# A change to a kernel

A Trainium2 kernel in raw Bass. Each change is traced through the code before it is run; then its result is given, and at the end why.

## The inputs

From the reference program:

~~~python
D_MODEL = 1024
BATCH = 1
SEQ = 256
DEPTH = 2
CTX_LEN = 256
GRID_W = 64
N_MOD = 9
D_FF = 2816
NORM_EPS = 1e-6
RWKV_HEAD = 64
D_RWKV = 3 * D_MODEL // 4
RWKV_HEADS = D_RWKV // RWKV_HEAD
DECAY_RANK = 64
ICLR_RANK = 64
GATE_RANK = 128
DECAY_SCALE = 0.606531
GN_EPS = 64e-5
D_FOURIER = D_MODEL // 4
FOURIER_GROUPS = 4
FOURIER_GROUP = D_FOURIER // FOURIER_GROUPS
D_A_IN = 3 * D_RWKV + DECAY_RANK + ICLR_RANK + GATE_RANK
D_EVEN_IN = D_A_IN + D_FOURIER
D_MIX_EVEN = D_RWKV + D_FOURIER
D_CONV = 3 * D_MODEL // 4
CONV_WIDTH = 31
POOL_WIDTHS = (2, 4, 8, 16)
D_POOL = D_MODEL // 4
POOL_GROUP = D_POOL // len(POOL_WIDTHS)
D_ODD_IN = 2 * D_CONV + D_POOL
D_MIX_ODD = D_CONV + D_POOL
HEAD_DIM = 64
ATTN_GROUPS = ((128, 1), (512, 4), (2048, 16))
N_GROUPS = len(ATTN_GROUPS)
HEADS_PER_GROUP = 6
N_ATTN_HEADS = N_GROUPS * HEADS_PER_GROUP
ATTN_WIDTH = N_ATTN_HEADS * HEAD_DIM
ATTN_OUT_WIDTH = HEADS_PER_GROUP * HEAD_DIM
NUM_BUCKETS = 32
MAX_DISTANCE = 2048
def setup_inputs(seed=0):
    out = dict(first_inputs(seed))
    for name, value in second_inputs(seed + 1).items():
        if name != "x":
            out[name + "_2"] = value
    return out
def setup_inputs(seed=0):
    import zlib
    import numpy as np
    out = dict(_drawn_inputs(seed))
    spreads = {}
    factors = {'ctx': 3.959,
     'c_ctx': 5.756,
     'e_k_k': 7.526,
     'e_gn_w': 7.342,
     'e_gn_b': 28.0,
     'o_conv_b': 8.0,
     'o_cnorm_g': 6.131,
     'o_pool_scale': 4.365,
     'rel_bias_2': 8.0,
     'b_in_2': 8.0}
    for name, (base, spread) in spreads.items():
        noise = np.random.default_rng([zlib.crc32(name.encode()), seed]).standard_normal(out[name].shape)
        drawn = base * np.exp(spread * noise) if base else spread * noise
        out[name] = __import__('jax').numpy.asarray(drawn.astype(out[name].dtype))
    for name, factor in factors.items():
        out[name] = (out[name] * factor).astype(out[name].dtype)
    return out
~~~

## The kernel

This version passes the check below. Parts that the changes do not touch are left out, as marked.

~~~python
from contextlib import ExitStack, contextmanager
import numpy as np
import concourse.bass as bass
from concourse import mybir
F32 = mybir.dt.float32
ALU = mybir.AluOpType
ACT = mybir.ActivationFunctionType
AX_X = mybir.AxisListType.X
P = 128
D = 1024
KD = D // P
SEQ = 256
DFF = 2816
KF = DFF // P
RW = 768
KR = RW // P
NMOD = 9
DS = 0.606531
GN_EPS = 64e-5
CONVW = 31
POOLW = (2, 4, 8, 16)
HEADS = 6
GROUPS = ((128, 1), (512, 4), (2048, 16))
RET_H = 4
ALPHA = 4 ** 0.25
NEG = -1.0e30
RING = 4
SLOT = 2048
DOWN_SLOT = 11 * P
STREAM = [(f"ada{_l}", 36, 1, "cols", "ada_w", _l, 0) for _l in range(2)]
def _ffn(name, gate_up, up, down, l):
    return [(name + "_gu", 22, 1, "pair", gate_up, l, up), (name + "_down", 16, 2, "down", down, l, 0)]
STREAM += _ffn("f1_0", "ffn1_w_gu", DFF, "ffn1_w_down", 0)
STREAM += [("e_in", 11, 1, "cols", "e_w_in", 0, 0), ("e_out", 4, 1, "cols", "e_w_out", 0, 0)]
STREAM += _ffn("f2_0", "ffn2_w_gu", DFF, "ffn2_w_down", 0) + _ffn("f1_1", "ffn1_w_gu", DFF, "ffn1_w_down", 1)
STREAM += [("o_in", 6, 1, "pair", "o_w_in", 0, RW), ("o_q", 1, 1, "cols", "o_w_in", 0, 2 * RW),
           ("o_out", 4, 1, "cols", "o_w_out", 0, 0)]
STREAM += _ffn("f2_1", "ffn2_w_gu", DFF, "ffn2_w_down", 1)
for _l in range(2):
    STREAM += [(f"qk_a{_l}", 9, 1, "cols", "w_in_2", _l, 0), (f"v_a{_l}", 5, 1, "cols", "w_in_2", _l, 2304),
               (f"qk_r{_l}", 8, 1, "cols", "w_in_2", _l, 3456), (f"v_r{_l}", 8, 1, "cols", "w_in_2", _l, 5504),
               (f"g_r{_l}", 8, 1, "cols", "w_in_2", _l, 7552), (f"gate{_l}", 8, 1, "cols", "w_in_2", _l, 9600),
               (f"ap{_l}", 4, 1, "flat", "w_attn_proj_2", _l, 0), (f"rp{_l}", 8, 1, "tall", "w_ret_proj_2", _l, 0),
               (f"out{_l}", 4, 1, "cols", "w_out_2", _l, 0)]
    STREAM += _ffn(f"fx_{_l}", "w_ffn_gate_2", "w_ffn_up_2", "w_ffn_down_2", _l)
WEIGHTS = ("ada_w", "ffn1_w_gu", "ffn1_w_down", "ffn2_w_gu", "ffn2_w_down", "e_w_in", "e_w_out", "o_w_in", "o_w_out",
           "w_in_2", "w_attn_proj_2", "w_ret_proj_2", "w_out_2", "w_ffn_gate_2", "w_ffn_up_2", "w_ffn_down_2")
class Stage:
    pass
def place_stages():
    table, slot, group = {}, 0, 0
    for name, slots, per_group, cut, matrix, layer, col in STREAM:
        st = Stage()
        st.slots, st.per_group, st.cut, st.matrix, st.layer, st.col = slots, per_group, cut, matrix, layer, col
        st.first, st.group = slot, group
        table[name] = st
        slot, group = slot + slots, group + slots // per_group
    return table
ST = place_stages()
VEC = {}
_at = 0
for _name, _n in [("cc", 16), ("ada_b", 2 * 144), ("norm_g", 2 * 48), ("final_g", KD), ("mu", 20), ("w0", 12),
                  ("a0", 12), ("k_k", 6), ("k_a", 6), ("r_k", 6), ("gn_w", 6), ("gn_b", 6), ("conv_w", 6 * CONVW),
                  ("conv_b", 6), ("cnorm_g", 6), ("pool_scale", 2), ("b_in", 2 * 66), ("ln", 2 * 4 * KD),
                  ("eps6", 1), ("eps5", 1), ("gneps", 1)]:
    VEC[_name] = (_at, _n)
    _at += _n
NVEC = _at
class Steps:
    def __init__(self, known):
        self.known, self.found, self.count, self.open = known, {}, {}, {}
        self.sems = {}
    def step(self, name):
        engine = name.split(".")[0]
        assert name not in self.found, name
        self.count[engine] = self.count.get(engine, 0) + 1
        self.found[name] = [self.count[engine], 0]
        if engine in self.open:
            self.open[engine].append(name)
        return self.sems[engine], 1
    def past(self, name, i=0):
        if self.known is None:
            return self.sems[name.split(".")[0]], 1
        at, per = self.known[name]
        return self.sems[name.split(".")[0]], (at + per * i if per else at)
    @contextmanager
    def loop(self, eng, engine, turns):
        start = self.count.get(engine, 0)
        self.open[engine] = []
        with eng.Fori(0, turns) as i:
            yield i
        per = self.count.get(engine, 0) - start
        for name in self.open.pop(engine):
            self.found[name][1] = per
        self.count[engine] = start + per * turns
# ... lines 96 to 100 left out
        self.pos = (st.first + j) % RING
        self.turn = (st.first + j) // RING + i
        g = j // st.per_group
        self.group = st.group + g + (RING // st.per_group) * i
        self.par = (st.group + g) % 2
        self.opens = j % st.per_group == 0
        self.closes = j % st.per_group == st.per_group - 1
        self.half = j % st.per_group
        self.item = g + (RING // st.per_group) * i
def program(nc, A, known):
    S = Steps(known)
    step, past = S.step, S.past
    with ExitStack() as ctx:
        def sb(name, *shape):
            return ctx.enter_context(nc.sbuf_tensor(name, [P, *shape], F32))
        def sem(name):
            return ctx.enter_context(nc.semaphore(name))
        ring = sb("ring", RING, SLOT)
        h = sb("h", 2, KD, SEQ)
        y = sb("y", 2, KD, SEQ)
        vec = sb("vec", NVEC)
        mod = sb("mod", 2, NMOD, KD, 2)
        gain = sb("gain", 2, 3, KD, 2)
        gate = sb("gate", 2, 3, KD, 2)
        csil = sb("csil", KD, 2)
        ones = sb("ones", P)
        blk = sb("blk", P)
        ident = sb("ident", P)
        rs = sb("rs", 2, SEQ)
        sg = sb("sg", 2, 2 * SEQ)
        arena_floats = 36500
        arena = sb("arena", arena_floats)
        ps = ctx.enter_context(nc.psum_tensor("ps", [P, 8, 512], F32))
        cursor = [0]
        def take(*shape):
            n = int(np.prod(shape))
            ap = arena[:, cursor[0]:cursor[0] + n]
            cursor[0] += n
            assert cursor[0] <= arena_floats, (cursor[0], shape)
            letters = "abcde"[:len(shape)]
            if len(shape) > 1:
                ap = ap.rearrange(f"p ({' '.join(letters)}) -> p {' '.join(letters)}",
                                  **dict(zip(letters[1:], shape[1:])))
            return ap
        def V(name, k=0, n=1):
            at = VEC[name][0]
            if isinstance(k, int):
                return vec[:, at + k:at + k + n]
            return vec[:, bass.ds(k + at, n)]
        for e in ("pe", "dve", "act", "pool"):
            S.sems[e] = sem(f"{e}_step")
        landed = [sem(f"slot{k}_landed") for k in range(RING)]
        slots_used = sem("slots_used")
        psum_free = sem("psum_free")
        params_in = sem("params_in")
        even_in = sem("even_params_in")
        ups_in = sem("ups_in")
        pool_in = sem("pool_params_in")
# ... lines 159 to 163 left out
        def slots(eng, engine, name, peel=False):
            st = ST[name]
            full, rest = divmod(st.slots, RING)
            begin = 0
            if peel or full == 1:
                for j in range(RING):
                    s = Slot(st, 0, j)
                    s.key = f"{name}_p{j}"
                    yield s
                begin = 1
            if full - begin > 0:
                with S.loop(eng, engine, full - begin) as i:
                    for j in range(RING):
                        s = Slot(st, i + begin, j)
                        s.i, s.key = i, f"{name}_{j}"
                        yield s
            for j in range(rest):
                s = Slot(st, full, j)
                s.i, s.key = 0, f"{name}_r{j}"
                yield s
        def released(name):
            return ST[name].group + 2
        z_a = take(20, 2 * SEQ)
        z_f = take(2, 2 * SEQ)
        omu, hmu, omka = take(20), take(20), take(6)
        masks_at = cursor[0]
# ... lines 190 to 202 left out
        cursor[0] = big_at
# ... lines 204 to 229 left out
        cursor[0] = 0
# ... lines 231 to 239 left out
        pool_params = arena[:, pool_at:cursor[0]]
        CONV_PE = KR // 2
        cursor[0] = KF * 512
        taps = take(CONV_PE * CONVW, P)
        hid = arena[:, 0:KF * 512].rearrange("p (k s t) -> p k s t", k=KF, s=2)
        hid1 = arena[:, 0:KF * SEQ].rearrange("p (k s t) -> p k s t", k=KF, s=1)
        cursor[0] = 0
        qk_a = take(18, SEQ)
        v_a = take(2, 1280)
        qk_r = take(16, SEQ)
        v_r = take(2, 2048)
        g_r = take(16, SEQ)
        gates = take(16, SEQ)
# ... lines 253 to 258 left out
        cursor[0] = scratch_at
        rot_a, rot_b = take(2, SEQ), take(2, SEQ)
        cursor[0] = scratch_at
# ... lines 262 to 268 left out
        def seg2(bank, n=1):
            return ps[:, bank, :].rearrange("p (s t) -> p s t", s=2)
        dist_bias = pt_sb.rearrange("p a b -> p (a b)")[:, 0:512]
        strips = bass.AP(A["scratch"].tensor, 255, [[511, P], [P * 512, 18], [1, SEQ]])
        tile_done = sem("tile_done")
        LEVELS = 7
        ORDER = ((2, 3, 0, 1), (3, 2, 1, 0))
        QT = [(hd, qt) for hd in range(HEADS) for qt in range(2)]
        CONV_BANKS = (4, 1, 3)
        ADA_TURNS = 2 * ST["ada0"].slots // RING
        def landed_by(name, s):
            return 16 * (s.turn + 1) if name[:3] == "ada" else 32 * (s.turn + 1) - 16 * ADA_TURNS
        def adaln_slots(eng, engine, odd):
            for l in range(2):
                w = A["ada_w"][l].rearrange("(k p) m -> p k m", p=P)
                for s in slots(eng, engine, f"ada{l}", peel=(l == 0)):
                    if s.pos % 2 != odd:
                        continue
                    if not (isinstance(s.n, int) and s.n < RING):
                        eng.wait_ge(slots_used, s.n - (RING - 1))
                    eng.dma_start(ring[:, s.pos].rearrange("p (k m) -> p k m", k=KD),
                                  w[:, :, bass.ds(256 * s.l, 256)]).then_inc(landed[s.pos], 16)
        block = ctx.enter_context(nc.Block())
        @block.sync
        def _(sp):
            adaln_slots(sp, "sp", 0)
            for name, *_rest in STREAM[2:]:
                st = ST[name]
                w = A[st.matrix][st.layer].rearrange("(k p) m -> p k m", p=P)
                for s in slots(sp, "sp", name):
                    sp.wait_ge(slots_used, s.n - (RING - 1))
                    slot = ring[:, s.pos]
                    for q in range(2):
                        if st.cut == "cols":
                            dst = slot[:, q * 1024:(q + 1) * 1024].rearrange("p (k m) -> p k m", k=4)
                            src = w[:, 4 * q:4 * q + 4]
                            if name[:3] == "v_a" and s.key.endswith("r0"):
                                dst = slot.rearrange("p (k h m) -> p k h m", k=KD, h=2)[:, :, q]
                                src = w[:, :, st.col + 1024:st.col + 1152]
                            else:
                                src = src[:, :, bass.ds(st.col + 256 * s.l, 256)]
                        elif st.cut == "pair":
                            dst = slot.rearrange("p (k h m) -> p k h m", k=KD, h=2)[:, :, q]
                            src, col = w, q * st.col if isinstance(st.col, int) else 0
                            if q and not isinstance(st.col, int):
                                src = A[st.col][st.layer].rearrange("(k p) m -> p k m", p=P)
                            src = src[:, :, bass.ds(col + P * s.l, P)]
                        else:
                            k0, k1, at, width = {"down": ((0, 6), (6, 11)), "tall": ((0, 8), (8, 16)),
                                                 "flat": ((0, 2), (2, 3))}[st.cut][q] + \
                                {"down": (11 * s.half, P), "tall": (0, P), "flat": (0, 256)}[st.cut]
                            dst = slot[:, k0 * width:k1 * width].rearrange("p (k m) -> p k m", m=width)
                            src = w[:, at + k0:at + k1, bass.ds(width * s.item, width)]
                        sp.dma_start(dst, src).then_inc(landed[s.pos], 16)
            sp.wait_ge(*past("act.final"))
            sp.dma_start(A["out"], h[:, 0]).then_inc(out_done, 16)
            sp.wait_ge(out_done, 16)
        @block.gpsimd
        def _(pool):
            pool.dma_start(vec[:], A["vec"]).then_inc(params_in, 16)
            pool.dma_start(ones[:], A["mats"][0]).then_inc(params_in, 16)
            pool.dma_start(blk[:], A["mats"][1]).then_inc(params_in, 16)
            pool.dma_start(ident[:], A["mats"][2]).then_inc(params_in, 16)
            pool.dma_start(h[:], A["x"]).then_inc(params_in, 16)
            pool.wait_ge(psum_free, released("e_in"))
            pool.dma_start(masks, A["masks"]).then_inc(even_in, 16)
            pool.dma_start(dft, A["dft"]).then_inc(even_in, 16)
            nc.gpsimd.memset(shift_pad, 0.0).then_inc(*step("pool.pad_zero"))
            pool.dma_start(ups, A["ups"][0]).then_inc(ups_in, 16)
            with S.loop(pool, "pool", KR) as t:
                pool.wait_ge(*past("pe.up4", t))
                pool.dma_start(ups, A["ups"][bass.ds(t + 1, 1)][0]).then_inc(ups_in, 16)
                for d in range(2):
                    pool.wait_ge(*past(f"dve.kt{d}", t))
                    for hd in range(2):
                        own_rows = blk[:, 64 * hd:64 * hd + 1].to_broadcast([P, 512])
                        nc.gpsimd.tensor_tensor(bz[:, hd], bt, own_rows, ALU.mult)
                        last = nc.gpsimd.tensor_tensor(kz[:, hd], kt_, own_rows, ALU.mult)
                    last.then_inc(*step(f"pool.z{d}"))
                    for lev in range(LEVELS):
                        for hd in range(2):
                            if lev == 0:
                                pool.wait_ge(*past(f"dve.bmat{d}{hd}", t))
                            else:
                                pool.wait_ge(*past(f"pe.x{d}{lev - 1}{hd}", t))
                            if lev == 1:
                                pool.wait_ge(*past(f"dve.tt{d}0{hd}", t))
                            mask = level_mask[:, d, lev, :].unsqueeze(1).to_broadcast([P, 4, P])
                            nc.gpsimd.tensor_tensor(am[:, hd], bmat[:, hd, :, 0, :], mask,
                                                    ALU.mult).then_inc(*step(f"pool.am{d}{lev}{hd}"))
            pool.wait_ge(ups_in, 16 * (KR + 1))
            pool.wait_ge(psum_free, released("f1_1_gu"))
            pool.dma_start(rope, A["rope"]).then_inc(two_in, 16)
            pool.dma_start(decay, A["decay"]).then_inc(two_in, 16)
            pool.dma_start(sc_sb[0:32, 0, 0:512], A["onehot"]).then_inc(two_in, 16)
            pool.dma_start(sc_sb[0:32, 0, 512:530], A["rel_bias"]).then_inc(two_in, 16)
            pool.dma_start(sc_sb[0:18, 1, 0:512], A["distmask"]).then_inc(two_in, 16)
            at = VEC["conv_w"][0] + (KR - CONV_PE) * CONVW
            nc.gpsimd.tensor_tensor(taps[:, 0], ident[:], vec[:, at:at + 1].to_broadcast([P, P]), ALU.mult)
            with S.loop(pool, "pool", CONV_PE * CONVW - 1) as i:
                nc.gpsimd.tensor_tensor(taps[:, bass.ds(i + 1, 1)].rearrange("p a b -> p (a b)"), ident[:],
                                        vec[:, bass.ds(i + (at + 1), 1)].to_broadcast([P, P]), ALU.mult) \
                    .then_inc(*step("pool.tap"))
            pool.wait_ge(psum_free, released("o_in"))
            pool.dma_start(pool_params, A["pool_params"]).then_inc(pool_in, 16)
            for l in range(2):
                if l:
                    pool.wait_ge(psum_free, released("g_r0"))
                pool.dma_start(brow, A["brow"][l:l + 1, :].to_broadcast([P, 3328])).then_inc(brow_in, 16)
        @block.tensor
        def _(pe):
            mm = nc.tensor.matmul
            def linear(name, x, n, kts=KD, tiles=2, rows=P):
                st = ST[name]
                for s in slots(pe, "pe", name):
                    pe.wait_ge(landed[s.pos], landed_by(name, s))
                    if s.opens:
                        pe.wait_ge(psum_free, s.group + 1)
                    for m in range(tiles):
                        for k in range(kts):
                            w = ring[:, s.pos, (k * tiles + m) * P:(k * tiles + m + 1) * P]
                            if n == 2:
                                out, rhs_ = ps[:, 2 * s.par + m, 0:2], x(k)
                            elif n == SEQ:
                                out, rhs_ = ps[:, 2 * s.par + m, 0:SEQ], x(k + kts * s.half)
                            else:
                                out, rhs_ = seg2(2 * s.par + m), x(k + kts * s.half)
                            last = mm(out, w, rhs_, start=(k == 0 and s.opens), stop=(k == kts - 1 and s.closes))
                    last.then_inc(slots_used, 1)
            def linear_tok(name, x):
                for s in slots(pe, "pe", name):
                    pe.wait_ge(landed[s.pos], landed_by(name, s))
                    pe.wait_ge(psum_free, s.group + 1)
                    for tt in range(2):
                        for k in range(KD):
                            last = mm(ps[:, 2 * s.par + tt, 0:SEQ], x(k)[:, tt * P:(tt + 1) * P],
                                      ring[:, s.pos, k * 256:(k + 1) * 256], start=(k == 0), stop=(k == KD - 1))
                    last.then_inc(slots_used, 1)
            def sum_tiles(name, parts, out, ready):
                for k, part in enumerate(parts):
                    if ready(k):
                        pe.wait_ge(*past(ready(k)))
                    last = mm(out, ones[:], part, start=(k == 0), stop=(k == len(parts) - 1))
                last.then_inc(*step(f"pe.{name}"))
            def norm(name, segs):
                sum_tiles(f"{name}_sum", [y[:, 0:segs, k, :] for k in range(KD)],
                          seg2(4)[:, 0:segs], lambda k: f"act.{name}_sq{k // 4}" if k % 4 == 0 else None)
                pe.wait_ge(*past(f"act.{name}_y"))
            def ffn(name, x, n):
                linear(name + "_gu", x, n)
                pe.wait_ge(psum_free, released(name + "_down"))
                hx = (lambda k: hid[:, k]) if n == 512 else (lambda k: hid1[:, k, 0])
                linear(name + "_down", hx, n, kts=11, tiles=1)
            y2 = lambda k: y[:, :, k, :]
            y1 = lambda k: y[:, 0, k, :]
            h1 = lambda k: h[:, 0, k, :]
            pe.wait_ge(params_in, 80)
            pe.wait_ge(*past("act.csil"))
            linear("ada0", lambda k: csil[:, k, :], 2)
            linear("ada1", lambda k: csil[:, k, :], 2)
            norm("n0", 2)
            ffn("f1_0", y2, 512)
            norm("n1", 2)
            linear("e_in", y2, 512)
            pe.wait_ge(psum_free, released("e_out"))
            pe.wait_ge(even_in, 32)
            for c in range(4):
# ... lines 436 to 605 left out
            for l in range(2):
# ... lines 607 to 682 left out
                def layer_norm(name):
                    sum_tiles(f"{name}_mean", [h[:, 0, k] for k in range(KD)], ps[:, 4, 0:SEQ], lambda k: None)
                    sum_tiles(f"{name}_var", [h[:, 0, k] for k in range(KD)], ps[:, 5, 0:SEQ],
                              lambda k: f"act.{name}_sq" if k == 0 else None)
                    pe.wait_ge(*past(f"act.{name}_y"))
                pe.wait_ge(psum_free, released(f"fx_{l}_gu"))
                layer_norm(f"ln{l}0")
                ffn(f"fx_{l}", h1, SEQ)
                pe.wait_ge(psum_free, ST[f"fx_{l}_down"].group + 8 + 2)
                layer_norm(f"ln{l}1")
        @block.scalar
        def _(act):
            f = nc.scalar.activation
            def norm(name, before, segs, l, idx, final=False):
                act.wait_ge(psum_free, released(before))
                for q in range(2):
                    f(y[:, 0:segs, 4 * q:4 * q + 4, :], h[:, 0:segs, 4 * q:4 * q + 4, :], ACT.Square) \
                        .then_inc(*step(f"act.{name}_sq{q}"))
                act.wait_ge(*past(f"pe.{name}_sum"))
                f(rs[:, 0:segs], seg2(4)[:, 0:segs], ACT.Sqrt, bias=V("eps6"), scale=1.0 / D) \
                    .then_inc(*step(f"act.{name}_std"))
                for k in range(KD):
                    act.wait_ge(*past(f"dve.{name}_y{k}"))
                    if final:
                        last = f(h[:, 0, k], y[:, 0, k], ACT.Copy)
                    else:
                        for sgm in range(segs):
                            last = f(y[:, sgm, k], y[:, sgm, k], ACT.Identity,
                                     bias=mod[:, l, 3 * idx, k, sgm:sgm + 1])
                last.then_inc(*step(f"act.{name}_y"))
            def gate_up(name, n):
                for s in slots(act, "act", name + "_gu"):
                    act.wait_ge(slots_used, s.n + 1)
                    f(sg[:, s.par, 0:n], ps[:, 2 * s.par, 0:n], ACT.Silu).then_inc(*step(f"act.{s.key}"))
            act.wait_ge(params_in, 80)
            f(csil[:].rearrange("p a b -> p (a b)"), V("cc", 0, 16), ACT.Silu).then_inc(*step("act.csil"))
            adaln_slots(act, "act", 1)
            act.wait_ge(*past("dve.gates"))
            norm("n0", "f1_0_gu", 2, 0, 0)
            gate_up("f1_0", 512)
            norm("n1", "e_in", 2, 0, 1)
            act.wait_ge(psum_free, released("e_out"))
            act.wait_ge(*past("dve.z_done"))
            f(z_a[0:64, 18], z_a[0:64, 18], ACT.Tanh)
            f(z_a[:, 19], z_a[:, 19], ACT.Sigmoid).then_inc(*step("act.mix_acts"))
            for c in range(4):
# ... lines 729 to 802 left out
                def soften(n):
                    qt = QT[n][1]
                    act.wait_ge(*past(f"dve.nm{l}_{n}"))
                    width = P * (qt + 1)
                    view = sc_sb[:, n % 2].rearrange("p (g t) -> p g t", g=3)[:, :, 0:width]
                    f(view, view, ACT.Exp, bias=a_nm[:, n % 2:n % 2 + 1], accum_out=a_l[:, n % 2:n % 2 + 1]) \
                        .then_inc(*step(f"act.e{l}_{n}"))
# ... lines 810 to 833 left out
                def layer_norm(name, which):
                    act.wait_ge(*past(f"dve.{name}_cen"))
                    f(h[:, 0], y[:, 0], ACT.Square).then_inc(*step(f"act.{name}_sq"))
                    act.wait_ge(*past(f"pe.{name}_var"))
                    f(rs[:, 0], ps[:, 5, 0:SEQ], ACT.Sqrt, bias=V("eps5"), scale=1.0 / D).then_inc(*step(f"act.{name}_std"))
                    for k in range(KD):
                        act.wait_ge(*past(f"dve.{name}_y{k}"))
                        last = f(h[:, 0, k], h[:, 0, k], ACT.Identity, bias=V("ln", (4 * l + 2 * which + 1) * KD + k))
                    last.then_inc(*step(f"act.{name}_y" if (l, which) != (1, 1) else "act.final"))
                    if (l, which) == (1, 1):
                        f(rs[:, 1, 0:1], V("eps5"), ACT.Copy).then_inc(*step(f"act.{name}_y"))
# ... lines 845 to 848 left out
        def _(v):
            tt, ts, stt = nc.vector.tensor_tensor, nc.vector.tensor_scalar, nc.vector.scalar_tensor_tensor
            links = [0]
            def link(ins):
                links[0] += 1
                name = f"dve.link{links[0]}"
                ins.then_inc(*step(name))
                return name
            def norm(name, segs, gains):
                v.wait_ge(*past(f"act.{name}_std"))
                nc.vector.reciprocal(rs[:, 0:segs], rs[:, 0:segs]).then_inc(*step(f"dve.{name}_rstd"))
                v.wait_ge(*past(f"dve.{name}_rstd"))
                for k in range(KD):
                    for sgm in range(segs):
                        last = stt(y[:, sgm, k], h[:, sgm, k], gains(k, sgm), rs[:, sgm], ALU.mult, ALU.mult)
                    last.then_inc(*step(f"dve.{name}_y{k}"))
            def gate_up(name, n):
                hx = hid if n == 512 else hid1
                for s in slots(v, "dve", name + "_gu"):
                    v.wait_ge(*past(f"act.{s.key}", s.i))
                    out = hx[:, bass.ds(s.l, 1)].rearrange("p k s t -> p (k s t)")
                    tt(out, sg[:, s.par, 0:n], ps[:, 2 * s.par + 1, 0:n], ALU.mult).then_inc(psum_free, 1)
            def add_gated(name, segs, l, which, tiles):
                for s in slots(v, "dve", name):
                    if not s.closes:
                        continue
                    v.wait_ge(slots_used, s.n + 1)
                    for m in range(tiles):
                        k = tiles * s.item + m
                        for sgm in range(segs):
                            at = (3 * l + which) * 2 * KD
                            hv = h[:, sgm, bass.ds(k, 1), :].rearrange("p a b -> p (a b)")
                            last = stt(hv, ps[:, 2 * s.par + m, sgm * SEQ:(sgm + 1) * SEQ],
                                       gate_f[:, bass.ds(at + 2 * k + sgm, 1)], hv, ALU.mult, ALU.add)
                    last.then_inc(psum_free, 1)
            gate_f = gate[:].rearrange("p a b c d -> p (a b c d)")
            mod_f = mod[:].rearrange("p a b c d -> p (a b c d)")
            v.wait_ge(params_in, 80)
            nc.vector.memset(rs[:], 0.0).then_inc(psum_free, 2)
            for l in range(2):
                for s in slots(v, "dve", f"ada{l}"):
                    v.wait_ge(slots_used, s.n + 1)
                    tt(mod_f[:, bass.ds(144 * l + 4 * s.l, 4)].rearrange("p (a b) -> p a b", a=2),
                       ps[:, 2 * s.par:2 * s.par + 2, 0:2],
                       V("ada_b", 144 * l + 4 * s.l, 4).rearrange("p (a b) -> p a b", a=2), ALU.add) \
                        .then_inc(psum_free, 1)
            v.wait_ge(psum_free, released("f1_0_gu"))
            for l in range(2):
                by = mod[:, l].rearrange("p (c m) k s -> p c m (k s)", m=3)
                stt(gain[:, l].rearrange("p c k s -> p c (k s)"), by[:, :, 1], 1.0,
                    V("norm_g", 48 * l, 48).rearrange("p (c k) -> p c k", c=3), ALU.add, ALU.mult)
                ts(gate[:, l, 0].rearrange("p k s -> p (k s)"), by[:, 0, 2], 0.5, None, ALU.mult)
                ts(gate[:, l, 1].rearrange("p k s -> p (k s)"), by[:, 1, 2], 1.0, None, ALU.mult)
                last = ts(gate[:, l, 2].rearrange("p k s -> p (k s)"), by[:, 2, 2], 0.5, None, ALU.mult)
            last.then_inc(*step("dve.gates"))
            v.wait_ge(*past("dve.gates"))
            gains = lambda l, idx: (lambda k, sgm: gain[:, l, idx, k, sgm:sgm + 1])
            norm("n0", 2, gains(0, 0))
            gate_up("f1_0", 512)
            add_gated("f1_0_down", 2, 0, 0, 1)
            norm("n1", 2, gains(0, 1))
            ts(omu, V("mu", 0, 20), -1.0, 1.0, ALU.mult, ALU.add)
            ts(omka, V("k_a", 0, 6), -1.0, 1.0, ALU.mult, ALU.add)
            ts(hmu, V("mu", 0, 20), 0.5, None, ALU.mult).then_inc(*step("dve.mus"))
            v.wait_ge(*past("dve.mus"))
            v.wait_ge(*past("pool.pad_zero"))
            for s in slots(v, "dve", "e_in"):
                v.wait_ge(slots_used, s.n + 1)
                two = ps[:, 2 * s.par:2 * s.par + 2, :]
                if s.key.endswith("r2"):
                    nc.vector.tensor_copy(z_f, two).then_inc(psum_free, 1)
                    continue
                pad, t_ = shift_pad[:, s.par], shift_t[:, s.par]
                nc.vector.tensor_copy(pad.rearrange("p m s t -> p (m s) t")[:, :, 1:SEQ + 1],
                                      two.rearrange("p m (s t) -> p (m s) t", s=2)).then_inc(psum_free, 1)
                v.wait_ge(psum_free, s.group + 3)
                padm = pad.rearrange("p m s t -> p (m s) t")
                tt(t_.rearrange("p m s t -> p (m s) t"), padm[:, :, 0:SEQ], padm[:, :, 2:SEQ + 2], ALU.add) \
                    .then_inc(*step(f"dve.{s.key}_t"))
                v.wait_ge(*past(f"dve.{s.key}_t", s.i))
                for m in range(2):
                    ts(t_[:, m], t_[:, m], hmu[:, bass.ds(2 * s.l + m, 1)], None, ALU.mult) \
                        .then_inc(*step(f"dve.{s.key}_h{m}"))
                for m in range(2):
                    v.wait_ge(*past(f"dve.{s.key}_h{m}", s.i))
                    last = stt(z_a[:, bass.ds(2 * s.l + m, 1), :].rearrange("p a (s t) -> p (a s) t", s=2),
                               pad[:, m, :, 1:SEQ + 1], omu[:, bass.ds(2 * s.l + m, 1)], t_[:, m], ALU.mult, ALU.add)
                last.then_inc(*step(f"dve.{s.key}_z"))
            v.wait_ge(*past("dve.e_in_r1_z"))
            v.wait_ge(psum_free, released("e_out"))
            nc.vector.memset(mid[:], 0.0).then_inc(*step("dve.z_done"))
            v.wait_ge(*past("act.four_out"))
# ... lines 941 to 1089 left out
            def biased(name, dst, at):
                for s in slots(v, "dve", name):
                    v.wait_ge(slots_used, s.n + 1)
                    for m in range(2):
                        last = ts(dst[:, bass.ds(2 * s.l + m, 1), :], ps[:, 2 * s.par + m:2 * s.par + m + 1, 0:SEQ],
                                  V("b_in", at + m + 2 * s.l), None, ALU.add)
                    last.then_inc(psum_free, 1)
            def biased_tok(name, dst, at):
                for s in slots(v, "dve", name):
                    v.wait_ge(slots_used, s.n + 1)
                    row = brow[:, bass.ds(at + 256 * s.l, 256)]
                    tt(dst[:, :, bass.ds(256 * s.l, 256)], ps[:, 2 * s.par:2 * s.par + 2, 0:SEQ],
                       row.unsqueeze(1).to_broadcast([P, 2, 256]), ALU.add).then_inc(psum_free, 1)
# ... lines 1103 to 1183 left out
                def add_scaled(name, tiles):
                    for s in slots(v, "dve", name):
                        if not s.closes:
                            continue
                        v.wait_ge(slots_used, s.n + 1)
                        hv = h[:, 0, bass.ds(tiles * s.item, tiles), :]
                        stt(hv, hv, ALPHA, ps[:, 2 * s.par:2 * s.par + tiles, 0:SEQ], ALU.mult, ALU.add) \
                            .then_inc(psum_free, 1)
                def layer_norm(name, which):
                    v.wait_ge(*past(f"pe.{name}_mean"))
                    stt(y[:, 0], ps[:, 4, 0:SEQ].unsqueeze(1).to_broadcast([P, KD, SEQ]), -1.0 / D, h[:, 0],
                        ALU.mult, ALU.add).then_inc(*step(f"dve.{name}_cen"))
                    v.wait_ge(*past(f"act.{name}_std"))
                    nc.vector.reciprocal(rs[:, 0], rs[:, 0]).then_inc(*step(f"dve.{name}_rstd"))
                    v.wait_ge(*past(f"dve.{name}_rstd"))
                    for k in range(KD):
                        stt(h[:, 0, k], y[:, 0, k], V("ln", (4 * l + 2 * which) * KD + k), rs[:, 0], ALU.mult, ALU.mult) \
                            .then_inc(*step(f"dve.{name}_y{k}"))
# ... lines 1202 to 1210 left out
_OUT = (D, SEQ)
def _trace(nc, shapes, known):
    A = {k: nc.dram_tensor(f"in_{k}", s, F32, kind="ExternalInput").ap() for k, s in shapes.items()}
    A["out"] = nc.dram_tensor("out_0", (P, KD, SEQ), F32, kind="ExternalOutput").ap()
    A["scratch"] = nc.dram_tensor("dist_scratch", (18, P, 512), F32, kind="Internal").ap()
    return {name: tuple(at) for name, at in program(nc, A, known).found.items()}
def _constants():
    f = np.float32
    out = {}
    blk = np.kron(np.eye(2), np.ones((64, 64)))
    out["mats"] = np.stack([np.ones((P, P)), blk, np.eye(P)]).astype(f)
    s, t = np.arange(P)[:, None], np.arange(P)[None, :]
    levels = np.zeros((2, 7, P, P))
    for lev in range(7):
        m, b = 2 ** lev, 2 ** (lev + 1)
        same = s // b == t // b
        levels[0, lev] = same & (s % b < m) & (t % b >= m)
        levels[1, lev] = same & (s % b >= m) & (t % b < m)
    pair = np.stack([np.stack([s < t, s <= t]), np.stack([s > t, s >= t])]).astype(float)
    reset = np.broadcast_to((np.arange(P) > 0).astype(float), (P, 4, P))
    out["masks"] = np.concatenate([levels.transpose(2, 0, 1, 3).reshape(P, -1),
                                   pair.transpose(2, 0, 1, 3).reshape(P, -1), reset.reshape(P, -1)], 1).astype(f)
    c = 2 * np.pi * np.outer(np.arange(64), np.arange(64)) / 64
    n = 2 * np.pi * np.outer(np.arange(SEQ), np.arange(SEQ)) / SEQ
    ch = np.concatenate([np.kron(np.eye(2), np.cos(c) / 8), np.kron(np.eye(2), np.sin(c) / 8)], 1)
    tm = np.stack([np.cos(n) / 16, -np.sin(n) / 16]).reshape(2, 2, P, SEQ).transpose(2, 0, 1, 3)
    out["dft"] = np.concatenate([ch, tm.reshape(P, -1)], 1).astype(f)
    half = P
    inv = (10000.0 ** (-np.arange(half, dtype=f) / f(half))).astype(f)
    ang = (np.arange(SEQ, dtype=f)[:, None] * inv[None]).astype(f)
    out["rope"] = np.stack([np.cos(ang).T, np.sin(ang).T], 1).astype(f)
    lg = np.log(1.0 - 2.0 ** (-5.0 - np.arange(RET_H)))
    diff = (np.arange(SEQ)[None, :] - np.arange(SEQ)[:, None])
    dec = np.where(diff >= 0, np.exp(lg[:, None, None] * np.maximum(diff, 0)), 0.0) * 256 ** -0.5
    out["decay"] = dec.reshape(RET_H, 2, P, SEQ).transpose(2, 0, 1, 3).astype(f)
    dist = 383 - np.arange(512)
    large = 16 + (np.log(np.maximum(dist, 16) / 16) / np.log(2048 / 16) * 16).astype(np.int32)
    bucket = np.where(dist < 16, dist, np.minimum(large, 31))
    out["onehot"] = ((np.arange(32)[:, None] == bucket[None]) & (dist >= 0)[None]).astype(f)
    mask = np.zeros((18, 512))
    for g, (window, dil) in enumerate(GROUPS):
        mask[g * 6:g * 6 + 6] = np.where((dist >= 0) & (dist <= window) & (dist % dil == 0), 0.0, NEG)
    out["distmask"] = mask.astype(f)
    band = np.zeros((4, SEQ, SEQ))
    for g, w in enumerate(POOLW):
        for t_ in range(SEQ):
            lo, hi = max(t_ - w // 2, 0), min(t_ + (w - 1 - w // 2), SEQ - 1)
            band[g, lo:hi + 1, t_] += 1.0 / (hi - lo + 1)
            band[g, t_, t_] -= 1.0
    out["band"] = band.reshape(4, 2, P, SEQ).transpose(2, 0, 1, 3).astype(f)
    return out
def _layout(x):
    f = np.float32
    tiles = lambda a: np.ascontiguousarray(np.asarray(a, f).reshape(-1, P).T)
# ... lines 1265 to 1267 left out
        b = np.asarray(x["b_in_2"][l], f)
        at = np.cumsum([0, 1152, 1152, 1152, 1024, 1024, 2048, 2048, 1024, 1024])
        b_feat.append(tiles(np.concatenate([b[at[0]:at[2]], b[at[3]:at[5]], b[at[6]:at[9]]])))
        b_rows.append(np.concatenate([b[at[2]:at[3]], np.zeros(P, f), b[at[5]:at[6]]]))
    con = _constants()
    arrays = {name: x[name] for name in WEIGHTS}
    vec = np.zeros((P, NVEC), f)
    def put(name, a):
        at, n = VEC[name]
        vec[:, at:at + n] = a
    put("cc", np.stack([tiles(x["c"][0]), tiles(x["c_ctx"])], 2).reshape(P, -1))
    put("ada_b", np.concatenate([twice(x["ada_b"][l]) for l in range(2)], 1))
    put("norm_g", np.concatenate([twice(x["norm_g"][l]) for l in range(2)], 1))
    for name in ("k_k", "k_a", "r_k", "gn_w", "gn_b", "mu", "w0", "a0"):
        put(name, tiles(x["e_" + name]))
    put("final_g", tiles(x["final_g"]))
    put("conv_w", np.asarray(x["o_conv_w"][0], f).T.reshape(KR, P, CONVW).transpose(1, 0, 2).reshape(P, -1))
# ... lines 1285 to 1297 left out
        cols = slice(t * P, (t + 1) * P)
# ... lines 1299 to 1316 left out
    arrays = _layout(inputs)
    shapes = {k: v.shape for k, v in arrays.items()}
    known = None
    for _ in range(2):
# ... lines 1321 to 1326 left out
~~~

## The check

Each version is built for the chip and then run in the instruction-level simulator with its race detector on. The run must end, and the outputs must be finite and agree with the reference within bounds. A version can fail by a data race, a semaphore race, a deadlock, NaN or inf, wrong values, a read of memory that it has not written, or a refusal by the build. The simulator fills memory that was never written with NaN and refuses most reads of bytes that still belong to an earlier tile.

## Change 1, to the kernel above

~~~diff
--- before.py
+++ after.py
@@ -27,7 +27,12 @@
 RING = 4
 SLOT = 2048
 DOWN_SLOT = 11 * P
-STREAM = [(f"ada{_l}", 36, 1, "cols", "ada_w", _l, 0) for _l in range(2)]
+STREAM = []
+ADA_TILES = 72
+ADA_PAIRS = 2 * ADA_TILES // 2
+ADA_RING = 8
+ADA_FIRST = 16
+ADA_GU, ADA_DOWN = 3, 4
 def _ffn(name, gate_up, up, down, l):
     return [(name + "_gu", 22, 1, "pair", gate_up, l, up), (name + "_down", 16, 2, "down", down, l, 0)]
 STREAM += _ffn("f1_0", "ffn1_w_gu", DFF, "ffn1_w_down", 0)
@@ -43,7 +48,7 @@
                (f"ap{_l}", 4, 1, "flat", "w_attn_proj_2", _l, 0), (f"rp{_l}", 8, 1, "tall", "w_ret_proj_2", _l, 0),
                (f"out{_l}", 4, 1, "cols", "w_out_2", _l, 0)]
     STREAM += _ffn(f"fx_{_l}", "w_ffn_gate_2", "w_ffn_up_2", "w_ffn_down_2", _l)
-WEIGHTS = ("ada_w", "ffn1_w_gu", "ffn1_w_down", "ffn2_w_gu", "ffn2_w_down", "e_w_in", "e_w_out", "o_w_in", "o_w_out",
+WEIGHTS = ("ffn1_w_gu", "ffn1_w_down", "ffn2_w_gu", "ffn2_w_down", "e_w_in", "e_w_out", "o_w_in", "o_w_out",
            "w_in_2", "w_attn_proj_2", "w_ret_proj_2", "w_out_2", "w_ffn_gate_2", "w_ffn_up_2", "w_ffn_down_2")
 class Stage:
     pass
@@ -59,7 +64,7 @@
 ST = place_stages()
 VEC = {}
 _at = 0
-for _name, _n in [("cc", 16), ("ada_b", 2 * 144), ("norm_g", 2 * 48), ("final_g", KD), ("mu", 20), ("w0", 12),
+for _name, _n in [("ada_b", 2 * 144), ("norm_g", 2 * 48), ("final_g", KD), ("mu", 20), ("w0", 12),
                   ("a0", 12), ("k_k", 6), ("k_a", 6), ("r_k", 6), ("gn_w", 6), ("gn_b", 6), ("conv_w", 6 * CONVW),
                   ("conv_b", 6), ("cnorm_g", 6), ("pool_scale", 2), ("b_in", 2 * 66), ("ln", 2 * 4 * KD),
                   ("eps6", 1), ("eps5", 1), ("gneps", 1)]:
@@ -122,7 +127,6 @@
         mod = sb("mod", 2, NMOD, KD, 2)
         gain = sb("gain", 2, 3, KD, 2)
         gate = sb("gate", 2, 3, KD, 2)
-        csil = sb("csil", KD, 2)
         ones = sb("ones", P)
         blk = sb("blk", P)
         ident = sb("ident", P)
@@ -149,6 +153,8 @@
             return vec[:, bass.ds(k + at, n)]
         for e in ("pe", "dve", "act", "pool"):
             S.sems[e] = sem(f"{e}_step")
+        cond_in = sem("cond_in")
+        ada_landed = [sem(f"ada{k}_landed") for k in range(ADA_RING)]
         landed = [sem(f"slot{k}_landed") for k in range(RING)]
         slots_used = sem("slots_used")
         psum_free = sem("psum_free")
@@ -180,6 +186,17 @@
             for j in range(rest):
                 s = Slot(st, full, j)
                 s.i, s.key = 0, f"{name}_r{j}"
+                yield s
+        def slots_flat(name):
+            st = ST[name]
+            for j in range(st.slots):
+                s = Slot(st, 0, 0)
+                s.i, s.l, s.n, s.key = 0, j, st.first + j, f"{name}_u{j}"
+                s.pos, s.turn = (st.first + j) % RING, (st.first + j) // RING
+                g = j // st.per_group
+                s.group, s.par, s.item = st.group + g, (st.group + g) % 2, g
+                s.opens, s.half = j % st.per_group == 0, j % st.per_group
+                s.closes = s.half == st.per_group - 1
                 yield s
         def released(name):
             return ST[name].group + 2
@@ -243,6 +260,10 @@
         taps = take(CONV_PE * CONVW, P)
         hid = arena[:, 0:KF * 512].rearrange("p (k s t) -> p k s t", k=KF, s=2)
         hid1 = arena[:, 0:KF * SEQ].rearrange("p (k s t) -> p k s t", k=KF, s=1)
+        cursor[0] = KF * 512
+        ada_ring = take(ADA_RING, 2, D)
+        cond = take(2, D)
+        ada_products = take(2, D)
         cursor[0] = 0
         qk_a = take(18, SEQ)
         v_a = take(2, 1280)
@@ -275,28 +296,19 @@
         ORDER = ((2, 3, 0, 1), (3, 2, 1, 0))
         QT = [(hd, qt) for hd in range(HEADS) for qt in range(2)]
         CONV_BANKS = (4, 1, 3)
-        ADA_TURNS = 2 * ST["ada0"].slots // RING
         def landed_by(name, s):
-            return 16 * (s.turn + 1) if name[:3] == "ada" else 32 * (s.turn + 1) - 16 * ADA_TURNS
-        def adaln_slots(eng, engine, odd):
-            for l in range(2):
-                w = A["ada_w"][l].rearrange("(k p) m -> p k m", p=P)
-                for s in slots(eng, engine, f"ada{l}", peel=(l == 0)):
-                    if s.pos % 2 != odd:
-                        continue
-                    if not (isinstance(s.n, int) and s.n < RING):
-                        eng.wait_ge(slots_used, s.n - (RING - 1))
-                    eng.dma_start(ring[:, s.pos].rearrange("p (k m) -> p k m", k=KD),
-                                  w[:, :, bass.ds(256 * s.l, 256)]).then_inc(landed[s.pos], 16)
+            return 32 * (s.turn + 1)
+        def ada_sum_of(n):
+            return n + min(n + 1, 5 * KD)
         block = ctx.enter_context(nc.Block())
         @block.sync
         def _(sp):
-            adaln_slots(sp, "sp", 0)
-            for name, *_rest in STREAM[2:]:
+            for name, *_rest in STREAM:
                 st = ST[name]
                 w = A[st.matrix][st.layer].rearrange("(k p) m -> p k m", p=P)
-                for s in slots(sp, "sp", name):
-                    sp.wait_ge(slots_used, s.n - (RING - 1))
+                for s in slots(sp, "sp", name, peel=(name == "f1_0_gu")):
+                    if not (isinstance(s.n, int) and s.n < RING):
+                        sp.wait_ge(slots_used, s.n - (RING - 1))
                     slot = ring[:, s.pos]
                     for q in range(2):
                         if st.cut == "cols":
@@ -325,11 +337,17 @@
             sp.wait_ge(out_done, 16)
         @block.gpsimd
         def _(pool):
+            pool.dma_start(cond.rearrange("p a b -> p (a b)"), A["cond"].to_broadcast([P, 2 * D])).then_inc(cond_in, 16)
             pool.dma_start(vec[:], A["vec"]).then_inc(params_in, 16)
+            for n in range(ADA_RING):
+                pool.dma_start(ada_ring[:, n], A["ada_t"][n]).then_inc(ada_landed[n], 16)
             pool.dma_start(ones[:], A["mats"][0]).then_inc(params_in, 16)
             pool.dma_start(blk[:], A["mats"][1]).then_inc(params_in, 16)
             pool.dma_start(ident[:], A["mats"][2]).then_inc(params_in, 16)
             pool.dma_start(h[:], A["x"]).then_inc(params_in, 16)
+            for n in range(ADA_RING, ADA_PAIRS):
+                pool.wait_ge(*past(f"dve.ada_sum{ada_sum_of(2 * (n - ADA_RING) + 1)}"))
+                pool.dma_start(ada_ring[:, n % ADA_RING], A["ada_t"][n]).then_inc(ada_landed[n % ADA_RING], 16)
             pool.wait_ge(psum_free, released("e_in"))
             pool.dma_start(masks, A["masks"]).then_inc(even_in, 16)
             pool.dma_start(dft, A["dft"]).then_inc(even_in, 16)
@@ -387,9 +405,7 @@
                     for m in range(tiles):
                         for k in range(kts):
                             w = ring[:, s.pos, (k * tiles + m) * P:(k * tiles + m + 1) * P]
-                            if n == 2:
-                                out, rhs_ = ps[:, 2 * s.par + m, 0:2], x(k)
-                            elif n == SEQ:
+                            if n == SEQ:
                                 out, rhs_ = ps[:, 2 * s.par + m, 0:SEQ], x(k + kts * s.half)
                             else:
                                 out, rhs_ = seg2(2 * s.par + m), x(k + kts * s.half)
@@ -423,9 +439,6 @@
             y1 = lambda k: y[:, 0, k, :]
             h1 = lambda k: h[:, 0, k, :]
             pe.wait_ge(params_in, 80)
-            pe.wait_ge(*past("act.csil"))
-            linear("ada0", lambda k: csil[:, k, :], 2)
-            linear("ada1", lambda k: csil[:, k, :], 2)
             norm("n0", 2)
             ffn("f1_0", y2, 512)
             norm("n1", 2)
@@ -714,12 +727,14 @@
                 for s in slots(act, "act", name + "_gu"):
                     act.wait_ge(slots_used, s.n + 1)
                     f(sg[:, s.par, 0:n], ps[:, 2 * s.par, 0:n], ACT.Silu).then_inc(*step(f"act.{s.key}"))
+            act.wait_ge(cond_in, 16)
+            f(cond, cond, ACT.Silu).then_inc(*step("act.cond"))
             act.wait_ge(params_in, 80)
-            f(csil[:].rearrange("p a b -> p (a b)"), V("cc", 0, 16), ACT.Silu).then_inc(*step("act.csil"))
-            adaln_slots(act, "act", 1)
-            act.wait_ge(*past("dve.gates"))
+            act.wait_ge(*past("dve.gain0_0"))
             norm("n0", "f1_0_gu", 2, 0, 0)
-            gate_up("f1_0", 512)
+            for s in slots_flat("f1_0_gu"):
+                act.wait_ge(slots_used, s.n + 1)
+                f(sg[:, s.par], ps[:, 2 * s.par, :], ACT.Silu).then_inc(*step(f"act.{s.key}"))
             norm("n1", "e_in", 2, 0, 1)
             act.wait_ge(psum_free, released("e_out"))
             act.wait_ge(*past("dve.z_done"))
@@ -885,27 +900,62 @@
             mod_f = mod[:].rearrange("p a b c d -> p (a b c d)")
             v.wait_ge(params_in, 80)
             nc.vector.memset(rs[:], 0.0).then_inc(psum_free, 2)
-            for l in range(2):
-                for s in slots(v, "dve", f"ada{l}"):
-                    v.wait_ge(slots_used, s.n + 1)
-                    tt(mod_f[:, bass.ds(144 * l + 4 * s.l, 4)].rearrange("p (a b) -> p a b", a=2),
-                       ps[:, 2 * s.par:2 * s.par + 2, 0:2],
-                       V("ada_b", 144 * l + 4 * s.l, 4).rearrange("p (a b) -> p a b", a=2), ALU.add) \
-                        .then_inc(psum_free, 1)
-            v.wait_ge(psum_free, released("f1_0_gu"))
-            for l in range(2):
-                by = mod[:, l].rearrange("p (c m) k s -> p c m (k s)", m=3)
-                stt(gain[:, l].rearrange("p c k s -> p c (k s)"), by[:, :, 1], 1.0,
-                    V("norm_g", 48 * l, 48).rearrange("p (c k) -> p c k", c=3), ALU.add, ALU.mult)
-                ts(gate[:, l, 0].rearrange("p k s -> p (k s)"), by[:, 0, 2], 0.5, None, ALU.mult)
-                ts(gate[:, l, 1].rearrange("p k s -> p (k s)"), by[:, 1, 2], 1.0, None, ALU.mult)
-                last = ts(gate[:, l, 2].rearrange("p k s -> p (k s)"), by[:, 2, 2], 0.5, None, ALU.mult)
-            last.then_inc(*step("dve.gates"))
-            v.wait_ge(*past("dve.gates"))
+            nc.vector.memset(mod[:], 0.0).then_inc(*step("dve.mod_zero"))
+            v.wait_ge(*past("dve.mod_zero"))
+            v.wait_ge(*past("act.cond"))
+            ada_at, ada_sums = [0], [0]
+            def adaln(count):
+                for n in range(ada_at[0], min(ada_at[0] + count, 2 * ADA_TILES)):
+                    l, col = divmod(n, ADA_TILES)
+                    if n % 2 == 0:
+                        v.wait_ge(ada_landed[n // 2 % ADA_RING], 16 * (n // 2 // ADA_RING + 1))
+                    for sgm in range(2 if l == 0 and col < 5 * KD else 1):
+                        m = ada_sums[0]
+                        if m >= 2:
+                            v.wait_ge(*past(f"dve.ada_sum{m - 2}"))
+                        nc.vector.tensor_tensor_reduce(
+                            ada_products[:, m % 2], ada_ring[:, n // 2 % ADA_RING, n % 2], cond[:, sgm], 1.0,
+                            V("ada_b", 144 * l + 2 * col + sgm), ALU.mult, ALU.add,
+                            mod[:, l, col // KD, col % KD, sgm:sgm + 1]).then_inc(*step(f"dve.ada_sum{m}"))
+                        ada_sums[0] = m + 1
+                    assert m == ada_sum_of(n)
+                    ada_at[0] = n + 1
+            def gain_of(l, c):
+                v.wait_ge(*past(f"dve.ada_sum{ada_sum_of(ADA_TILES * l + KD * (3 * c + 2) - 1)}"))
+                stt(gain[:, l, c].rearrange("p k s -> p (k s)"), mod[:, l, 3 * c + 1].rearrange("p k s -> p (k s)"), 1.0,
+                    V("norm_g", 48 * l + 16 * c, 16), ALU.add, ALU.mult).then_inc(*step(f"dve.gain{l}_{c}"))
+            def gate_of(l, c):
+                v.wait_ge(*past(f"dve.ada_sum{ada_sum_of(ADA_TILES * l + KD * (3 * c + 3) - 1)}"))
+                ts(gate[:, l, c].rearrange("p k s -> p (k s)"), mod[:, l, 3 * c + 2].rearrange("p k s -> p (k s)"),
+                   1.0 if c == 1 else 0.5, None, ALU.mult).then_inc(*step(f"dve.gate{l}_{c}"))
+            adaln(ADA_FIRST)
+            gain_of(0, 0)
+            v.wait_ge(*past("dve.gain0_0"))
             gains = lambda l, idx: (lambda k, sgm: gain[:, l, idx, k, sgm:sgm + 1])
             norm("n0", 2, gains(0, 0))
-            gate_up("f1_0", 512)
-            add_gated("f1_0_down", 2, 0, 0, 1)
+            for s in slots_flat("f1_0_gu"):
+                v.wait_ge(*past(f"act.{s.key}"))
+                tt(hid[:, s.l].rearrange("p s t -> p (s t)"), sg[:, s.par], ps[:, 2 * s.par + 1, :], ALU.mult) \
+                    .then_inc(psum_free, 1)
+                adaln(ADA_GU)
+            gate_of(0, 0)
+            v.wait_ge(*past("dve.gate0_0"))
+            for s in slots_flat("f1_0_down"):
+                if s.closes:
+                    v.wait_ge(slots_used, s.n + 1)
+                    for sgm in range(2):
+                        hv = h[:, sgm, s.item, :]
+                        last = stt(hv, ps[:, 2 * s.par, sgm * SEQ:(sgm + 1) * SEQ], gate[:, 0, 0, s.item, sgm:sgm + 1], hv,
+                                   ALU.mult, ALU.add)
+                    last.then_inc(psum_free, 1)
+                adaln(ADA_DOWN)
+            adaln(2 * ADA_TILES)
+            for l in range(2):
+                for c in range(3):
+                    if (l, c) != (0, 0):
+                        gain_of(l, c)
+                        gate_of(l, c)
+            v.wait_ge(*past("dve.gate1_2"))
             norm("n1", 2, gains(0, 1))
             ts(omu, V("mu", 0, 20), -1.0, 1.0, ALU.mult, ALU.add)
             ts(omka, V("k_a", 0, 6), -1.0, 1.0, ALU.mult, ALU.add)
@@ -1271,11 +1321,13 @@
         b_rows.append(np.concatenate([b[at[2]:at[3]], np.zeros(P, f), b[at[5]:at[6]]]))
     con = _constants()
     arrays = {name: x[name] for name in WEIGHTS}
+    cols = np.asarray(x["ada_w"], f).transpose(0, 2, 1).reshape(ADA_PAIRS, 2, P, D)
+    arrays["ada_t"] = cols.transpose(0, 2, 1, 3)
+    arrays["cond"] = np.concatenate([np.asarray(x["c"][0], f), np.asarray(x["c_ctx"], f)])[None]
     vec = np.zeros((P, NVEC), f)
     def put(name, a):
         at, n = VEC[name]
         vec[:, at:at + n] = a
-    put("cc", np.stack([tiles(x["c"][0]), tiles(x["c_ctx"])], 2).reshape(P, -1))
     put("ada_b", np.concatenate([twice(x["ada_b"][l]) for l in range(2)], 1))
     put("norm_g", np.concatenate([twice(x["norm_g"][l]) for l in range(2)], 1))
     for name in ("k_k", "k_a", "r_k", "gn_w", "gn_b", "mu", "w0", "a0"):
~~~

### Trace

**Step 1. The hunks in order.**
- `STREAM = []`: the two 36-slot ada stages leave; new constants `ADA_PAIRS` = 72, `ADA_RING` = 8.
- `WEIGHTS` loses `ada_w`; `VEC` loses `cc`; `csil` goes.
- New semaphores `cond_in` and `ada_landed[0..7]`.
- `slots_flat` unrolls a stage.
- Arena views `ada_ring`, `cond`, `ada_products` start at `KF * 512`.
- `landed_by` becomes `32 * (s.turn + 1)`; `adaln_slots` goes; `ada_sum_of` arrives.
- SP streams from `f1_0_gu`, peeled.
- Pool loads `cond` and 72 ada pairs.
- PE loses the `n == 2` path.
- ACT applies Silu to `cond`, then waits on `dve.gain0_0`.
- DVE computes `mod` by `tensor_tensor_reduce` between FFN slots.
- Host: `ada_t`, `cond`.

**Step 2. Stream numbering.** 72 slots and 72 groups disappear, a multiple of 4 and of 2, so every later `pos` and `par` is unchanged. Stage `f1_0_gu` has slots 0..21 and groups 0..21; down has slots 22..37 and groups 22..29; `e_in` starts at group 30. Each slot receives two DMAs of 16 per turn, so turn 0 waits for 32 and turn 5 for 192. That matches the new `landed_by`. On SP, slots 0..3 are integers below RING and skip the wait. Slot 4 waits `slots_used >= 1`, and slot 21 waits 18. No refill overtakes PE.

**Step 3. PSUM credits.** The memset of `rs` gives 2. PE for group 0 waits 1, group 1 waits 2, group 2 waits 3 (after DVE drains group 0), and group 21 waits 22. Down is entered at 24 = 2 + 22, after every `hid` write. ACT overwrites `sg[:, par]` for slot n only after `slots_used >= n + 1`, behind PE's wait for the drain of group n-2. In down, only closing slots add, so the count ends at 32. `released("e_in")` is also 32.

**Step 4. Ada indices.** `ada_sum_of(0)` = 0 + 1 = 1, and tile 0 makes sums 0 and 1. `ada_sum_of(39)` = 79; tile 40 makes one sum, 80, and 40 + 40 = 80. Tile 143 gives 183. The assert holds throughout. Step names are unique.

**Step 5. The ada ring.** The first eight DMAs need no wait. DMA 8 waits for sum `ada_sum_of(1)` = 3, the last reader of pair 0. DMA 71 waits for tile 127, pair 63, in the same slot 7. DVE waits 16 for pair 0, 32 for pair 8, and 16 * 9 = 144 for pair 71. Each slot has its own semaphore with one DMA in flight, as the Trainium skill's page "DMA: Bandwidth & Descriptors" asks for. Tiles 0..15 use pairs 0..7, already issued, and Pool waits only on earlier sums, so no cycle forms. The five `params_in` DMAs precede Pool's waiting loop, so the 80 arrives.

**Step 6. Producers of `mod`, `gain` and `gate`.** `mod` is zeroed, and `dve.mod_zero` is waited for. `cond` is loaded, ACT waits 16 and applies Silu in place, and DVE waits `act.cond`. `gain_of(0, 0)` needs tile 15, and 16 tiles are done. ACT's n0 bias is chunk 0, tiles 0..7, behind `dve.gain0_0`. `gate_of(0, 0)` needs tile 23; 16 + 66 = 82 tiles are done. The others follow tile 143, and `dve.gate1_2` is waited for before n1. `ada_products` alternates, with a wait on sum m - 2 before each overwrite. Nothing unwritten is read.

**Step 7. Values.** 2 * 9216 columns reshape into 72 pairs of 2 tiles by 128 columns. Tile `col` is chunk `col // 8`, k `col % 8`. The bias index `144 * l + 2 * col + sgm` follows the old flattened `mod` order. Each partition holds a full 1024-long column, and `cond` is broadcast to all 128 partitions, so the product sum plus bias is the old matmul result. Context values exist for chunks 0..4 of layer 0, which covers the n0, f1_0 and n1 uses. Chunk 5 for segment 1 stays 0. Does `e_out` update the context segment? That call is in lines left out.

**Step 8. The reduce instruction.** Both tensor inputs are fp32 SBUF at partition 0, so the Vector page's different-quadrant hang does not apply. The scalar is a `[P, 1]` operand, and the accumulator goes to SBUF. The Trainium skill does not say how this builder treats a pointer initial value. The argument positions are consistent with scale 1.0, multiply, add.

**Step 9. Arena space.** 11264 + 16384 = 27648; `cond` ends at 29696; products end at 31744, under 36500. `hid` ends at 11264, so there is no overlap with live FFN data. `taps` overlays this range, but Pool writes it only after `released("f1_1_gu")`.

**Step 10. Work past the release.** Down starts with 82 tiles, and each slot adds 4. After slot index 14 the count is 142. Slot 15 raises `psum_free` to 32 and only then runs `adaln(4)`, tiles 142 and 143. These read ring slot 7 (25600..27648) and `cond`, and write products up to 31744. Pool at 32 issues `masks`, `dft`, the `shift_pad` memset and `ups`. Is anything live overwritten? `masks` starts at 11264 + 46 = 11310 if placed at `masks_at`. It is 1792 + 512 + 512 = 2816 floats, and `dft` is 256 + 1024 = 1280, ending near 15406 if adjacent. Those bytes are ring slots 0..2, whose last readers are tiles 128..133, before the incrementing `stt` on the in-order Vector queue. `shift_pad` is 2 * 2 * 2 * 258 = 2064 floats. Its place and that of `ups` are in lines left out; a race needs one to reach 25600. Following the masks closely they would stay well under it. The printed lines show no overlap.

**Step 11. Neighbours in e_in.** `omu` and `hmu` overlay ring slot 0, and DVE writes them after waiting `dve.gate1_2`. `z_a` lies in the old `hid` range; PE's last down read precedes `slots_used >= 38`, which DVE waited for. ACT's n1 Square of `h` waits 32, after the last gated add.

**Step 12. Weighing.** No certain fault follows from the printed lines. The riskiest new access is the pair of tile sums after the final down release. For `masks` and `dft` at their expected place it lies clear of them, and the earlier readers of those bytes are closed by `last.then_inc(psum_free, 1)` following tile 141; for `shift_pad` and `ups` it rests on the unprinted layout. Lesser doubts are the context gate of `e_out` and the reduce's pointer operand. The forecast is a pass.

Verdict before the run: it passes the check (chance of passing: 73 in 100).

### Result

The version passed the check. It also gave the right result on a Trainium2 chip.

## Why change 1 passed

A near version failed with a data race:

~~~text
RaceCondition: Single-core race (core 0)
WRITE(arena) without proper synchronization with prior op WRITE(arena) which is DVE instruction #3, but this WRITE is only synchronized with DVE instructions through #2.
Prior Instruction I-8300 : DVE TENSOR_TENSOR_REDUCE wait:S[ada0_landed]>=16 out=[dt.float32@arena_set+29696:[[36500, 128], [1, 1024]], dt.float32@mod_set:[[288, 128], [1, 1]]] in=[dt.float32@arena_set+11264:[[36500, 128], [1, 1024]], dt.float32@arena_set+27648:[[36500, 128], [1, 1024]], dt.float32@vec_set:[[865, 128], [1, 1]], 1] isa_opcode=174 verify=True op_name=TENSOR_TENSOR_REDUCE rd1_en=True subdim=0 shape=CustomDveShape.TTSS imm2=0.0 row=1 perf_max=0 stateful=False 
[cut]
~~~

From that version to this one (the hunks that bear on the fault; 2 others are left out):

~~~diff
--- before.py
+++ after.py
@@ -264,5 +264,5 @@
         ada_ring = take(ADA_RING, 2, D)
         cond = take(2, D)
-        ada_junk = take(D)
+        ada_products = take(2, D)
         cursor[0] = 0
         qk_a = take(18, SEQ)
@@ -902,5 +904,5 @@
             v.wait_ge(*past("dve.mod_zero"))
             v.wait_ge(*past("act.cond"))
-            ada_at = [0]
+            ada_at, ada_sums = [0], [0]
             def adaln(count):
                 for n in range(ada_at[0], min(ada_at[0] + count, 2 * ADA_TILES)):
@@ -909,16 +911,20 @@
                         v.wait_ge(ada_landed[n // 2 % ADA_RING], 16 * (n // 2 // ADA_RING + 1))
                     for sgm in range(2 if l == 0 and col < 5 * KD else 1):
-                        last = nc.vector.tensor_tensor_reduce(
-                            ada_junk, ada_ring[:, n // 2 % ADA_RING, n % 2], cond[:, sgm], 1.0,
+                        m = ada_sums[0]
+                        if m >= 2:
+                            v.wait_ge(*past(f"dve.ada_sum{m - 2}"))
+                        nc.vector.tensor_tensor_reduce(
+                            ada_products[:, m % 2], ada_ring[:, n // 2 % ADA_RING, n % 2], cond[:, sgm], 1.0,
                             V("ada_b", 144 * l + 2 * col + sgm), ALU.mult, ALU.add,
-                            mod[:, l, col // KD, col % KD, sgm:sgm + 1])
-                    last.then_inc(*step(f"dve.ada{n}"))
+                            mod[:, l, col // KD, col % KD, sgm:sgm + 1]).then_inc(*step(f"dve.ada_sum{m}"))
+                        ada_sums[0] = m + 1
+                    assert m == ada_sum_of(n)
                     ada_at[0] = n + 1
             def gain_of(l, c):
-                v.wait_ge(*past(f"dve.ada{ADA_TILES * l + KD * (3 * c + 2) - 1}"))
+                v.wait_ge(*past(f"dve.ada_sum{ada_sum_of(ADA_TILES * l + KD * (3 * c + 2) - 1)}"))
                 stt(gain[:, l, c].rearrange("p k s -> p (k s)"), mod[:, l, 3 * c + 1].rearrange("p k s -> p (k s)"), 1.0,
                     V("norm_g", 48 * l + 16 * c, 16), ALU.add, ALU.mult).then_inc(*step(f"dve.gain{l}_{c}"))
             def gate_of(l, c):
-                v.wait_ge(*past(f"dve.ada{ADA_TILES * l + KD * (3 * c + 3) - 1}"))
+                v.wait_ge(*past(f"dve.ada_sum{ada_sum_of(ADA_TILES * l + KD * (3 * c + 3) - 1)}"))
                 ts(gate[:, l, c].rearrange("p k s -> p (k s)"), mod[:, l, 3 * c + 2].rearrange("p k s -> p (k s)"),
                    1.0 if c == 1 else 0.5, None, ALU.mult).then_inc(*step(f"dve.gate{l}_{c}"))
~~~

The place that broke in the near version was the throwaway product buffer of `nc.vector.tensor_tensor_reduce`. Every reduce writes 1024 floats there, and nothing reads them.

The near version had one `ada_junk`. The message names the first reduce: it waits `S[ada0_landed]>=16`, reads ring data at 11264 and `cond` at 27648, and writes `arena` at 29696. The later write is cut off; it is likely the `sgm` = 1 reduce of tile 0. It was synchronized only through DVE #2. Counting the `rs` and `mod` memsets as #1 and #2 makes the first reduce #3, which fits: the last wait on DVE's own work was `dve.mod_zero`. Program order on DVE gave the checker no ordering for two writes.

The passing version writes `ada_products[:, m % 2]`, gives each sum its own `dve.ada_sum{m}`, and from `m >= 2` executes `v.wait_ge(*past(f"dve.ada_sum{m - 2}"))`. Sums 0 and 1 write different halves, and sum 2 reuses the first half only after sum 0 completes. The deciding rule, that a same-engine rewrite on DVE needs proper synchronization such as a completion wait, comes from the message. The Vector page warns of same-engine read-after-write without a semaphore; it does not state this write-after-write case. No chip run of the near version is shown, so harm on a chip is not established.

The trace in hindsight. The forecast was right. Step 6 decided it: `ada_products` alternates, "with a wait on sum m - 2 before each overwrite".

Step 10 leans on "the in-order Vector queue" for tiles 128..133. The firmer closure is the wait chain: the last sum before the final release, 181 (tile 141), waited for sum 179, past tile 133's sum 173.

Step 12 ranked the late release above the buffer that actually failed nearby. Steps 7 and 10 rested on left-out lines (`e_out`, `shift_pad`, `ups`), and step 10 guessed the place of `masks`. The passed check settles those layout doubts for the checker, and step 8's pointer operand is accepted; the chip also gave the right result.

To carry over. When a change adds repeated Vector instructions with a discarded full-size output, check write against write on that buffer too. Match the number of halves to the distance of the completion wait: two halves need a wait or an explicit drain that covers the sum two before.
